# Delta-rule chunks 2 to 7 take their key products from DRAM instead of recomputing them on the tensor engine

A Trainium2 kernel in raw Bass, reviewed for correctness before it was run.

## The reference

~~~python
import math
import jax, jax.numpy as jnp
from jax import lax
import numpy as np
D_MODEL = 1024
BATCH = 1
SEQ = 1024
DEPTH = 1
D_MIX = D_MODEL
A_GROUPS = 8
A_GROUP_DIM = 64
A_WIDTH = A_GROUPS * A_GROUP_DIM
A_CONV = 3
DN_HEADS = 4
DN_HEAD_DIM = 128
DN_WIDTH = DN_HEADS * DN_HEAD_DIM
DN_CONV = 4
CHUNK = 64
D_FF = 2816
FF_CONV = 3
P_IN = 3 * A_WIDTH + 4 * DN_WIDTH + 2 * DN_HEADS
N_MOD = 6
EPS = 1e-6
kernel_name = "hybrid_shortconv_gdn_convffn_adaln"
def rmsnorm(x, w):
    xf = x.astype(jnp.float32)
    y = xf * lax.rsqrt(jnp.mean(xf * xf, axis=-1, keepdims=True) + EPS)
    return (y * w.astype(jnp.float32)).astype(x.dtype)
def l2norm(x):
    xf = x.astype(jnp.float32)
    return xf * lax.rsqrt(jnp.sum(xf * xf, axis=-1, keepdims=True) + EPS)
def causal_dwconv(x, w):
    width, ch = w.shape
    return lax.conv_general_dilated(
        x, w[:, None, :].astype(x.dtype), window_strides=(1,), padding=[(width - 1, 0)],
        dimension_numbers=('NWC', 'WIO', 'NWC'), feature_group_count=ch)
def to_chunks(t):
    b, l, h = t.shape[:3]
    t = t.reshape(b, l // CHUNK, CHUNK, h, *t.shape[3:])
    return jnp.moveaxis(t, 3, 1)
def gated_delta_rule(q, k, v, g, beta):
    b, l, h, dk = q.shape
    dv = v.shape[-1]
    q, k, v, g, beta = (to_chunks(t) for t in (q * dk ** -0.5, k, v, g, beta))
    g = jnp.cumsum(g, axis=-1)
    pos = jnp.arange(CHUNK)
    causal = pos[:, None] >= pos[None, :]
    strict = pos[:, None] > pos[None, :]
    gdiff = jnp.where(causal, g[..., :, None] - g[..., None, :], 0.0)
    decay = jnp.where(causal, jnp.exp(gdiff), 0.0)
    k_beta = k * beta[..., None]
    lower = jnp.where(strict, jnp.einsum('bhncd,bhnsd->bhncs', k_beta, k) * decay, 0.0)
    rhs = jnp.concatenate([v * beta[..., None], k_beta * jnp.exp(g)[..., None]], axis=-1)
    sol = lax.linalg.triangular_solve(lower, rhs, left_side=True, lower=True, unit_diagonal=True)
    u, w = sol[..., :dv], sol[..., dv:]
    intra = jnp.where(causal, jnp.einsum('bhncd,bhnsd->bhncs', q, k) * decay, 0.0)
    q_dec = q * jnp.exp(g)[..., None]
    k_dec = k * jnp.exp(g[..., -1:] - g)[..., None]
    chunk_decay = jnp.exp(g[..., -1])
    def step(state, inp):
        u_i, w_i, q_i, k_i, a_i, cd_i = inp
        v_new = u_i - jnp.einsum('bhcd,bhde->bhce', w_i, state)
        o_i = jnp.einsum('bhcd,bhde->bhce', q_i, state) + jnp.einsum('bhcs,bhse->bhce', a_i, v_new)
        state = state * cd_i[..., None, None] + jnp.einsum('bhcd,bhce->bhde', k_i, v_new)
        return state, o_i
    xs = tuple(jnp.moveaxis(t, 2, 0) for t in (u, w, q_dec, k_dec, intra, chunk_decay))
    state0 = jnp.zeros((b, h, dk, dv), jnp.float32)
    _, o = lax.scan(step, state0, xs)
    return jnp.transpose(o, (1, 0, 3, 2, 4)).reshape(b, l, h, dv)
def setup_inputs(seed: int = 0) -> dict:
    key = jax.random.key(seed)
    ks = jax.random.split(key, 20)
    f32 = jnp.float32
    def nrm(k, shape, s):
        return jax.random.normal(k, shape, f32) * s
    def gain(k, shape):
        return 1.0 + 0.02 * jax.random.normal(k, shape, f32)
    dt = jnp.exp(jax.random.uniform(ks[10], (DEPTH, DN_HEADS), f32, math.log(1e-3), math.log(1e-1)))
    return {
        'x': nrm(ks[0], (BATCH, SEQ, D_MODEL), 1.0),
        'c': nrm(ks[1], (BATCH, D_MODEL), 1.0),
        'ada_w': nrm(ks[2], (DEPTH, D_MODEL, N_MOD * D_MODEL), 0.5 * D_MODEL ** -0.5),
        'ada_b': nrm(ks[3], (DEPTH, N_MOD * D_MODEL), 0.02),
        'norm1_w': gain(ks[4], (DEPTH, D_MODEL)),
        'w_in': nrm(ks[5], (DEPTH, D_MODEL, P_IN), D_MODEL ** -0.5),
        'conv_a_w': nrm(ks[6], (DEPTH, A_CONV, A_WIDTH), A_CONV ** -0.5),
        'norm_a_w': gain(ks[7], (DEPTH, A_WIDTH)),
        'conv_qkv_w': nrm(ks[8], (DEPTH, DN_CONV, 3 * DN_WIDTH), DN_CONV ** -0.5),
        'a_log': jnp.log(jax.random.uniform(ks[9], (DEPTH, DN_HEADS), f32, 1.0, 16.0)),
        'dt_bias': dt + jnp.log(-jnp.expm1(-dt)),
        'norm_dn_w': gain(ks[11], (DEPTH, DN_HEAD_DIM)),
        'w_out': nrm(ks[12], (DEPTH, D_MIX, D_MODEL), D_MIX ** -0.5),
        'norm2_w': gain(ks[13], (DEPTH, D_MODEL)),
        'w_up': nrm(ks[14], (DEPTH, D_MODEL, 2 * D_FF), D_MODEL ** -0.5),
        'conv_ff_w': nrm(ks[15], (DEPTH, FF_CONV, 2 * D_FF), FF_CONV ** -0.5),
        'w_down': nrm(ks[16], (DEPTH, D_FF, D_MODEL), D_FF ** -0.5),
        'norm_f_w': gain(ks[17], (D_MODEL,)),
    }
def reference(x, c, ada_w, ada_b, norm1_w, w_in, conv_a_w, norm_a_w, conv_qkv_w, a_log,
              dt_bias, norm_dn_w, w_out, norm2_w, w_up, conv_ff_w, w_down, norm_f_w):
    b, l, _ = x.shape
    cut = np.cumsum([A_WIDTH, A_WIDTH, A_WIDTH, 3 * DN_WIDTH, DN_WIDTH, DN_HEADS]).tolist()
    c_act = jax.nn.silu(c)
    for i in range(DEPTH):
        mod = (c_act @ ada_w[i] + ada_b[i])[:, None, :]
        sh1, sc1, gt1, sh2, sc2, gt2 = jnp.split(mod, N_MOD, axis=-1)
        h = rmsnorm(x, norm1_w[i]) * (1.0 + sc1) + sh1
        p = h @ w_in[i]
        a_b, a_c, a_x, qkv, z, beta_logit, alpha = jnp.split(p, cut, axis=-1)
        ya = a_b * causal_dwconv(a_c * a_x, conv_a_w[i])
        ya = rmsnorm(ya.reshape(b, l, A_GROUPS, A_GROUP_DIM),
                     norm_a_w[i].reshape(A_GROUPS, A_GROUP_DIM)).reshape(b, l, A_WIDTH)
        qkv = jax.nn.silu(causal_dwconv(qkv, conv_qkv_w[i]))
        q, k, v = jnp.split(qkv.reshape(b, l, 3 * DN_HEADS, DN_HEAD_DIM), 3, axis=2)
        beta = jax.nn.sigmoid(beta_logit.astype(jnp.float32))
        g = -jnp.exp(a_log[i].astype(jnp.float32)) * jax.nn.softplus(
            alpha.astype(jnp.float32) + dt_bias[i].astype(jnp.float32))
        o = gated_delta_rule(l2norm(q), l2norm(k), v.astype(jnp.float32), g, beta).astype(x.dtype)
        o = rmsnorm(o, norm_dn_w[i]) * jax.nn.silu(z.reshape(b, l, DN_HEADS, DN_HEAD_DIM))
        yb = o.reshape(b, l, DN_WIDTH)
        y = jnp.concatenate([ya, yb], axis=-1) @ w_out[i]
        x = x + gt1 * y
        h = rmsnorm(x, norm2_w[i]) * (1.0 + sc2) + sh2
        gate, up = jnp.split(causal_dwconv(h @ w_up[i], conv_ff_w[i]), 2, axis=-1)
        x = x + gt2 * ((jax.nn.silu(gate) * up) @ w_down[i])
    return rmsnorm(x, norm_f_w)
_drawn_inputs = setup_inputs
def setup_inputs(seed=0):
    import zlib
    import numpy as np
    out = dict(_drawn_inputs(seed))
    spreads = {}
    factors = {'norm1_w': 6.676,
     'norm_a_w': 8.0,
     'a_log': 3.026,
     'norm_dn_w': 8.0,
     'norm2_w': 8.0,
     'norm_f_w': 2.887}
    for name, (base, spread) in spreads.items():
        noise = np.random.default_rng([zlib.crc32(name.encode()), seed]).standard_normal(out[name].shape)
        drawn = base * np.exp(spread * noise) if base else spread * noise
        out[name] = __import__('jax').numpy.asarray(drawn.astype(out[name].dtype))
    for name, factor in factors.items():
        out[name] = (out[name] * factor).astype(out[name].dtype)
    return out
~~~

## The kernel before

This version passed the check below.

Parts that the change does not touch are left out, as marked.

~~~python
import math
from contextlib import ExitStack
import concourse.bass as bass
from concourse import mybir
F32 = mybir.dt.float32
F32R = mybir.dt.float32r
ALU = mybir.AluOpType
ACT = mybir.ActivationFunctionType
AX_X = mybir.AxisListType.X
P = 128
KIB = 1024
BANK = 512
def ds(start, n):
    return bass.ds(start, n)
def build_program(nc, x, c, ada_w, ada_b, norm1_w, w_in, conv_a_w, norm_a_w, conv_qkv_w, a_log,
                  dt_bias, norm_dn_w, w_out, norm2_w, w_up, conv_ff_w, w_down, norm_f_w, out):
    L, D = x.shape[1], x.shape[2]
    DFF = w_down.shape[1]
    AW = conv_a_w.shape[2]
    DNW = conv_qkv_w.shape[2] // 3
    NH = a_log.shape[1]
    KT = D // P
    TT = L // P
    AT = AW // P
    FT = DFF // P
    NMOD = ada_b.shape[1] // D
    EPS = 1e-6
    GROUP = 64
    LEVELS = 7
    SUB = 32
    NB = P // SUB
    assert (L, D, AT, NH, DNW) == (1024, 1024, 4, 4, NH * P) and FT % 2 == 0
    ctx = ExitStack()
    with ctx:
# ... lines 35 to 61 left out
        B_LEVELS = list(range(int(math.log2(SUB)), LEVELS))
        LB = len(B_LEVELS)
        mask_built = sb("mask_built", o_w + 52 * KIB, [LB, P])
        NA_ROWS = KT * 3 + NMOD * KT + AT + 1 + 3 * AT
        NB_ROWS = 4 * 3 * NH + 2 * FT
        NC_ROWS = 2 * 2 * FT
# ... lines 68 to 107 left out
        WSLOTS = 3
# ... lines 109 to 123 left out
        egb = dn("egb", 1)
        dec = dn("dec", 2)
        gate_bc = dn("gate_bc", 3)
        rr = dn("rr", 4)
        vc = dn("vc", 5)
        um_done = dn("um_done", 6)
        kd = [dn("kd_0", 15), dn("kd_1", 7)]
        lt = dn("lt", 8, 2)
        tm = dn("tm", 10, 2)
        um = dn("um", 12, 2)
# ... lines 134 to 156 left out
        HOP = [4, 2, 4, P]
# ... lines 158 to 177 left out
        RING = 6
        SPLIT_AT = [64, 16, 0, 144, 32, 48]
        RAW_W_AT = [136, 192, 196, 76, 112, 116]
        RAW_A_AT = [140, 142, 28, 30, 120, 122]
# ... lines 182 to 188 left out
        act_dram = nc.dram_tensor("act_dram", [FT, P, L], F32).ap()
        gate_dram = nc.dram_tensor("gate_dram", [2, D], F32).ap()
        grid_dram = nc.dram_tensor("grid_dram", [2, NH * TT, P], F32).ap()
        kk_dram = nc.dram_tensor("kk_dram", [NH, TT, (P + 1) * P], F32).ap()
        inv_dram = nc.dram_tensor("inv_dram", [NH, TT, NB, SUB, SUB], F32).ap()
        ps = ctx.enter_context(nc.psum_tensor("ps", [P, 8, BANK], F32))
# ... lines 195 to 197 left out
        def sem(name):
            return ctx.enter_context(nc.semaphore(name))
        def sems(name, count):
            return [sem(f"{name}{n}") for n in range(count)]
        class s:
# ... lines 203 to 218 left out
            wo_raw_in = sem("wo_raw_in")
            dn_kc = sem("dn_kc")
            dn_vc = sem("dn_vc")
            dn_over = sem("dn_over")
# ... lines 223 to 292 left out
            dn_kt = sem("dn_kt")
            dn_a = sem("dn_a")
            dn_rr = sem("dn_rr")
            dn_dec = sem("dn_dec")
            dn_fall = sem("dn_fall")
            kk_early = sem("kk_early")
            dn_o_copied = sem("dn_o_copied")
            dn_t1 = sem("dn_t1")
# ... lines 301 to 332 left out
            dn_t_b = sem("dn_t_b")
            dn_kk = sem("dn_kk")
            dn_s = sem("dn_s")
            dn_vn = sem("dn_vn")
# ... lines 337 to 352 left out
        C_NA = C_ADAB + NMOD * KT
        C_DN = C_NA + AT
        C_CA = C_DN + 1
# ... lines 356 to 358 left out
        UNITS = 2 * KT
        TH = TT // 2
        M2, LO2 = UNITS, UNITS // 2
        TURN_BANKS = 5
        BA_BANK = [7, 0]
# ... lines 364 to 370 left out
        AX, AC, AB, K, Q, V, Z = range(7)
        NPOS = 7
        W_BASE = [2 * AW, AW, 0, 3 * AW + DNW, 3 * AW, 3 * AW + 2 * DNW, 3 * AW + 3 * DNW]
        W_SLOT = [0, 1, 2, 0, 1, 2, 1]
        USES = [W_SLOT.count(n) for n in range(WSLOTS)]
        T_BANK = [0, 2, 0, 2, 0, 2, 0]
        KK_BANK = 6
        LAST = [AX, K, Q, V, AC, AB, Z]
        LAST_BANK = [0, 2, 0, 2, 0, 2, 6]
        ADA_AFTER = {AX: [0], AC: [1], AB: [2], K: [3], Q: [4, 5], V: [6, 7]}
# ... lines 381 to 384 left out
            return j * USES[slot] + W_SLOT[:pos].count(slot) + 1
        def x_in(tt):
            return s.x_in[tt // 2]
        def raw_in(slot):
            return s.w_raw_in[slot]
        def nth(pos, j):
            return j * NPOS + pos + 1
        def slot_free(pos, j):
            before = [p for p in range(pos) if W_SLOT[p] == W_SLOT[pos]]
            if before:
                return nth(before[-1], j)
            last = max(p for p in range(NPOS) if W_SLOT[p] == W_SLOT[pos])
            return nth(last, j) - NPOS if pos == AX else j * NPOS
        (A_MASK, A_LT0, A_LT, A_ATT, A_KD) = range(1, 6)
        A_STEPS = A_KD
        B_STEPS = 3 * LB - 1
        (L_GRID, L_TAKEN, L_DIFF, L_MASKED, L_EXP, L_SCALED, L_CLEAR, L_IDENT, L_LOWER) = range(1, 10)
        L_DONE = L_LOWER + 2 * (SUB - 1)
        (M_GRID, M_GATES) = (16, 32)
        M_KK_IN = M_GATES + 16
        M_INV_OUT = M_KK_IN + 16
        M_INV_FIRST = M_INV_OUT + 16
        E_KK_OUT = 16 * NH
        E_INV_REST = E_KK_OUT + 16 * NH
        def wait_reuse(engine, sem, value):
            if not (isinstance(value, int) and value <= 0):
                engine.wait_ge(sem, value)
        def halves(ap, lev):
            b = 1 << lev
            return ap.rearrange("p h (a t n) -> p t (h a) n", t=2, n=b)
        def compact(ap, lev):
            return ap.rearrange("p (a n) -> p a n", n=1 << lev)
        def wo_part(k):
            return wo_split[k // 2][:, k % 2, :, :]
        def wo_raw_of(k):
            return h_room[:, ds(k, 1), :, 1, :].rearrange("p a t n -> p (a t) n")
        def osq(hd):
            return osq_room[:, hd, :, :] if hd < 2 else h_room[:, hd - 2, :, 1, :]
        PRODUCTS = (1, 6, 5, 7, 2, 3, 4)
        PRODUCTS_FIRST = (1, 2, 3, 6, 5, 7, 4)
        SPLITS = (1, 5, 7, 2, 6, 3, 4)
        SUMS = (5, 6, 7, 3)
        W_UNIT = {1: 12, 2: 13, 3: 11, 4: 0, 5: 9, 6: 8, 7: 10}
        ROWS2 = (0, 1, 4, 2, 5, 3, 6, 7)
        A_BANK, B_BANK, C_BANK, FIRST_BANK, GATE_BANK, UP_BANK = 2, 0, 1, 3, 4, 6
        def product_done(f, op):
            return 7 * f + (PRODUCTS_FIRST if f == 0 else PRODUCTS).index(op) + 1
        def split_done(f, op):
            return 7 * f + (PRODUCTS_FIRST if f == 0 else SPLITS).index(op) + 1
# ... lines 434 to 453 left out
        H_LATE = (3, 7, 6, 5, 4)
        H_LO = (7, 3, 6, 4)
# ... lines 456 to 471 left out
        STEPS = 2 * FT
        GROUPED = 4
        SLOT_FREED = (1, 5, 7, 2, 4, 4)
        RAW_FREED = (None, None, 5, 5, 3, 3)
        SUM_STEPS = 6
        TILE_BANK = (3, 2, 1, 0, 4, 5, 6, 7)
        SPLIT_HERE = 4
# ... lines 479 to 482 left out
        def _(sp):
# ... lines 484 to 510 left out
            def wait(sem, value):
                sp.wait_ge(sem, value)
                if not isinstance(value, int):
                    sp.sem_inc(s.sp_past_wait, 1)
            def load_w(pos, j):
                slot = W_SLOT[pos]
                columns = win_v[:, :, W_BASE[pos]:W_BASE[pos] + NH * P][:, :, ds(j * P, P)]
                if pos == AX and isinstance(j, int) and j == 0:
                    sp.wait_ge(s.cols_ready, 3)
                else:
                    wait(s.w_lo_done, slot_free(pos, j))
                sp.dma_start(w_raw[:, slot, :, :],
                             columns).then_inc(raw_in(slot), 16)
            def load_ada(b, j):
                first = GT1 * P + (j * 8 + b) * P
                if b < 2:
                    wait(s.ada_mm, j)
                else:
                    wait(s.ada_summed, j * 8 + b - 1)
                sp.dma_start(ada_raw[:, b % 2, :, :],
                             ada_v[:, :, ds(first, P)]).then_inc(
                                 s.ada_in[b % 2], 16)
            def load_gates(n):
                wait_reuse(sp, s.dn_egb, n)
                wait_reuse(sp, s.dn_dec, n)
                sp.dma_start(gate_bc[:, :, :], grid_dram[0].rearrange("(a h t) n -> a h t n", a=1, t=TT)[:, :, n, :]
                             .to_broadcast([P, NH, P])).then_inc(s.dn_gb, 16)
            def projection_loads(j):
                for pos in range(1, NPOS):
                    load_w(pos, j)
                    for b in ADA_AFTER[pos - 1]:
                        load_ada(b, j)
                load_w(AX, j + 1)
            def load_last(i):
                j, slot = NH - 1, W_SLOT[i]
                first = W_BASE[LAST[i]] + j * P
                sp.wait_ge(s.w_lo_done, slot_free(i, j))
                sp.dma_start(w_raw[:, slot, :, :], win_v[:, :, first:first + P]).then_inc(raw_in(slot), 16)
            def store_kk(hd):
                sp.wait_ge(s.kk_copied, hd + 1)
                sp.dma_start(kk_dram[hd, :, 0:P * P].rearrange("n (r c) -> r n c", c=P),
                             kk_rows[:, :, :]).then_inc(s.kk_early, 16)
            def load_kk():
                blocks = kk_dram.rearrange("h n (b e) -> (h n b) e", e=SUB * P + SUB)
                sp.dma_start(kk_lanes[:, 0, :, :],
                             blocks[:, 0:SUB * P].rearrange("l (r c) -> l r c", c=P)[:, :, 0:SUB]
                             ).then_inc(s.diag_moved, 16)
            def last_loads():
                j = NH - 1
                load_last(1)
                load_last(2)
                load_ada(0, j)
# ... lines 563 to 585 left out
                load_gates(0)
                sp.wait_ge(s.kk_early, E_KK_OUT)
                sp.wait_ge(s.diag_moved, M_GATES)
                load_kk()
                load_gates(1)
            load_w(AX, 0)
            sp.wait_ge(s.norm_lo, LO2)
            sp.wait_ge(s.norm_lo_odd, UNITS // 2)
            sp.wait_ge(s.ba_mm, UNITS)
            with sp.Fori(0, NH - 1) as j:
                projection_loads(j)
            last_loads()
            sp.wait_ge(s.lane_step, L_DONE)
            sp.dma_start(inv_dram.rearrange("(m h) n b r c -> (h n b) m (r c)", m=1),
                         inv_lanes[:, :, :, :].rearrange("p m r c -> p m (r c)")).then_inc(s.diag_moved, 16)
            sp.wait_ge(s.diag_moved, M_INV_OUT)
            sp.wait_ge(s.masks_ready, 2)
            inv_v = inv_dram.rearrange("h n b c i -> (b c) h n i")
            sp.dma_start(inv_rows[:, :, 0, :], inv_v[:, :, 0, :]).then_inc(s.diag_moved, 16)
            for hd in range(NH):
                sp.dma_start(inv_rows[:, hd, 1:TT, :], inv_v[:, hd, 1:TT, :]).then_inc(s.kk_early, 16)
            sp.wait_ge(s.mod_taken, NH)
            for n, column in enumerate((GT1, GT2)):
                sp.dma_start(gate_dram[n].rearrange("(k p) -> p k", p=P), mod[:, column:column + KT],
                             allow_slow_non_contiguous=True).then_inc(s.rows_moved, 16)
            sp.wait_ge(s.tile_mm, NH * NPOS)
            def load_w_out(first):
                for k in range(first, first + KT // 2):
                    sp.dma_start(wo_raw_of(k), wout_v[:, k, :].rearrange("p (a n) -> p a n", n=BANK)
                                 ).then_inc(s.wo_raw_in, 16)
            load_gates(2)
            sp.wait_ge(s.ada_mm, NH)
            sp.wait_ge(s.rows_moved, 32)
            sp.wait_ge(s.ya_norm, NH)
            sp.dma_start(gate_row[:, :], gate_dram[0].rearrange("(a n) -> a n", a=1).to_broadcast([P, D])
                         ).then_inc(s.rows_moved, 16)
            load_w_out(0)
            load_gates(3)
            sp.wait_ge(s.wo_raw_in, 16 * KT // 2)
            load_w_out(KT // 2)
            for n in range(4, TT):
                load_gates(n)
            for tt in range(0, TT, 2):
                sp.wait_ge(*((s.dn_kc, TT) if tt < TH else (s.dn_vc, TT)))
                sp.dma_start(x2[:, tt:tt + 2, :], x_pairs[:, tt:tt + 2, :]).then_inc(x_in(tt), 16)
            sp.wait_ge(s.out_mm, 2 * TT)
            def load_up(f):
                raw, arrived = w_up_raw[f % 2], s.up_raw_in[f % 2]
                if f == 1:
                    sp.wait_ge(s.out_mm, 4 * TT)
                if f >= 2:
                    sp.wait_ge(s.up_lo, 7 * (f - 1))
                sp.dma_start(raw[:, 0:2, :, :].rearrange("p a k n -> p (a k) n"),
                             wup_v[:, :, f * P:(f + 1) * P]).then_inc(arrived, 16)
                sp.dma_start(raw[:, 2:4, :, :].rearrange("p a k n -> p (a k) n"),
                             wup_v[:, :, DFF + f * P:DFF + (f + 1) * P]).then_inc(arrived, 16)
            def store_act(f):
                sp.wait_ge(s.act_ready, f + 1)
                sp.dma_start(act_dram[f], cg[:, :]).then_inc(s.act_out, 16)
            def load_down(n):
                th, f = n // FT, n % FT
                if n == 0:
                    sp.wait_ge(s.up_lo, 7 * (FT - 1))
                elif n == 1:
                    sp.wait_ge(s.up_lo, 7 * FT)
                elif n < RING:
                    sp.wait_ge(s.prod_mm, product_done(FT - 1, RAW_FREED[n]))
# ... lines 653 to 680 left out
            for n in range(RING, STEPS):
                load_down(n)
                if n >= FT + 8 and n < FT + 8 + TH:
                    store_out(n - FT - 8)
            for tt in range(TH, TT):
# ... lines 686 to 688 left out
        def _(pool):
# ... lines 690 to 794 left out
            last_round()
            def dn_a(n, slot):
                wait_reuse(pool, s.dn_r, n - 1)
                pool.wait_ge(s.dn_egb, n + 1)
                pool.wait_ge(s.dn_kc, n + 1)
                pool.tensor_tensor(kg[:, slot, :, :], kc[:, :, :], egb[:, :, :], ALU.mult).then_inc(s.dn_kg, 1)
                wait_reuse(pool, s.dn_o, n - 1)
# ... lines 802 to 819 left out
            pool.wait_ge(s.q_norm, NH)
            dn_a(0, 0)
            dn_a(1, 1)
            ya_lo(0)
            pool.wait_ge(s.rows_moved, 48)
# ... lines 825 to 830 left out
            with pool.Fori(0, TT // 2 - 1) as i:
                dn_a(2 * i + 2, 0)
                ya_lo(i + 1)
                dn_a(2 * i + 3, 1)
                gate_w_out(2 * i + 2)
                gate_w_out(2 * i + 3)
# ... lines 837 to 841 left out
            def h_lo(tt, op):
                i = tt % TH
                pool.wait_ge(s.norm_hi, norm2_top(tt, op))
                if op == 3 and tt < TT - 1:
                    pool.wait_ge(s.h_sum, SUM_STEPS * i + 5)
                full = h_raw(op, i) if tt < TH else h11(i) if op == 3 else h_full(op, i)
# ... lines 848 to 884 left out
            for n in range(1, TT):
                before = ROWS2[n - 1]
                if n >= 2 and ROWS2[n - 2] >= TH:
                    norm2_lo(ROWS2[n - 2])
                if before < TH:
# ... lines 890 to 914 left out
        def _(act):
            def wait(sem, value):
                act.wait_ge(sem, value)
                if not isinstance(value, int):
                    act.sem_inc(s.act_past_wait, 1)
            def proj_hi(pos, j, free=None):
# ... lines 921 to 970 left out
            def falls(n):
                wait_reuse(act, s.dn_a, (n - 1) * A_STEPS + A_ATT)
                if isinstance(n, int) and n == 0:
                    act.wait_ge(s.gate_step, 14)
# ... lines 975 to 977 left out
                act.wait_ge(s.dn_fall, NH * (n + 1))
                act.activation(dec[:, :, :], dec[:, :, :], ACT.Exp, scale=-1.0).then_inc(s.dn_dec, 1)
            def take_keys(n):
                wait_reuse(act, s.dn_kt, n)
                wait_reuse(act, s.dn_kg, n)
                act.activation(kc[:, :, :], k_t[:, :, ds(n * P, P)], ACT.Copy).then_inc(s.dn_kc, 1)
            def squares_of(store, j, n):
                act.activation(sq_hi[:, :], flat(store, j), ACT.Square).then_inc(s.sq_hi_done, 1)
            def proj_round(j):
# ... lines 987 to 1001 left out
                wait(s.conv_step, 11 * j + 5)
                act.activation(flat(k_t, j), flat(k_t, j), ACT.Silu).then_inc(s.silu_done, 1)
                wait(s.silu_done, 3 * j + 1)
                wait(s.ya_norm, j + 1)
# ... lines 1006 to 1027 left out
            def copy_kk(hd):
                wait(s.kk_mm, hd + 1)
                wait_reuse(act, s.kk_early, 16 * hd)
                act.activation(kk_rows[:, :, :].rearrange("p t n -> p (t n)"),
                               bank(KK_BANK, 2), ACT.Copy).then_inc(s.kk_copied, 1)
            def last_round():
# ... lines 1034 to 1044 left out
                wait(s.conv_step, conv + 3)
                act.activation(flat(k_t, j), flat(k_t, j), ACT.Silu).then_inc(s.silu_done, 1)
                wait(s.silu_done, silus + 1)
                wait(s.q_norm, j)
# ... lines 1049 to 1083 left out
            def spread(n, slot):
                if isinstance(n, int) and n == 0:
                    act.wait_ge(s.diag_moved, M_INV_FIRST)
                else:
                    act.wait_ge(s.kk_early, E_INV_REST)
                act.wait_ge(s.masks_ready, 1)
                wait_reuse(act, s.dn_b, (n - 1) * B_STEPS)
# ... lines 1091 to 1163 left out
            dn_step(TT, 0, False, True, True)
            wait(s.dn_a, TT * A_STEPS)
            wait(s.dn_kg, TT)
            wait(s.dn_qd, TT)
# ... lines 1168 to 1266 left out
            for n in range(1, TT):
# ... lines 1268 to 1271 left out
                norm2_scale(n)
                if n >= 2 and ROWS2[n - 2] >= TH:
                    norm2_stage(ROWS2[n - 2])
                if before < TH:
# ... lines 1276 to 1359 left out
            for n in range(4, STEPS):
                down_top(n)
                if n >= FT + 4 and n < FT + 4 + TH:
                    final_square(n - FT - 4)
            for tt in range(TH, TT):
                final_square(tt)
        @block.vector
        def _(dve):
# ... lines 1368 to 1405 left out
            for u in range(UNITS + 2):
                k = u % KT
                if u < UNITS:
# ... lines 1409 to 1415 left out
                    dve.tensor_scalar(hf[:, k, :], bank(2 + u % TURN_BANKS), scale1[:, k:k + 1],
                                      mod[:, SH1 + k:SH1 + k + 1], ALU.mult, ALU.add).then_inc(s.norm_hf, 1)
                if u >= 2 and u % 2:
                    v = u - 2
                    dve.wait_ge(s.norm_hi, v + 1)
# ... lines 1421 to 1460 left out
            def conv4(j, dst, src, kind):
                col = C_QKV + kind * NH + j
                place = (1, 0, 2)[kind]
                steps = 11 * j + 2 + 3 * place
                dve.wait_ge(s.conv_tapped, 4 * j + 2 + place)
                conv_tap(dst, src, col_b[:, ds(col + 2 * 3 * NH, 1)], 1, s.conv_step)
                dve.wait_ge(s.conv_step, steps + 1)
                conv_tap(dst, src, col_b[:, ds(col + 3 * NH, 1)], 2, s.conv_step)
                dve.wait_ge(s.conv_step, steps + 2)
                conv_tap(dst, src, col_b[:, ds(col, 1)], 3, s.conv_step)
            def squares_lo(store, j, n):
                dve.wait_ge(*((s.ya_raw, j + 1), (s.silu_done, 3 * j + 1), (s.silu_done, 3 * j + 2))[n])
                dve.wait_ge(*((s.q_norm, j), (s.ya_norm, j + 1), (s.k_norm, j + 1))[n])
                dve.tensor_tensor(sq[:, :], flat(store, j), flat(store, j), ALU.mult).then_inc(s.sq_raw, 1)
                dve.wait_ge(s.sq_raw, 3 * j + n + 1)
                dve.wait_ge(s.sq_hi_done, 3 * j + n + 1)
                dve.tensor_tensor(sq_lo[:, :], sq[:, :], sq_hi[:, :].bitcast(F32),
                                  ALU.subtract).then_inc(s.sq_ready, 1)
            def chunk_mask(n):
                dve.wait_ge(s.dn_dec, n + 1)
                dve.tensor_tensor(dec[:, :, :], dec[:, :, :],
                                  causal[:, :].unsqueeze(1).to_broadcast([P, NH, P]), ALU.mult).then_inc(s.dn_a, 1)
            def chunk_product(n, slot):
                dve.wait_ge(s.dn_a, n * A_STEPS + A_MASK)
                dve.wait_ge(s.dn_kk, n + 1)
                dve.tensor_tensor(lt[:, slot, :, :], bank(1, 1, P), dec[:, :, :], ALU.mult).then_inc(s.dn_a, 1)
            def chunk_lower(n, slot):
                dve.wait_ge(s.dn_a, n * A_STEPS + A_LT0)
                dve.tensor_tensor(lt[:, slot, :, :], lt[:, slot, :, :],
                                  beta[:, ds(n, 1), :].rearrange("p a h -> p (a h)").unsqueeze(2)
                                  .to_broadcast([P, NH, P]), ALU.mult).then_inc(s.dn_a, 1)
            def lane_gates():
                dve.wait_ge(s.diag_moved, M_GATES)
                dve.wait_ge(s.w_lo_done, nth(3, NH - 1))
                gates = gate_lanes[:, 0, :, :]
                dve.tensor_tensor(lower_lanes[:, :, :, :], gates.unsqueeze(2).to_broadcast([P, 1, SUB, SUB]),
                                  gates.unsqueeze(3).to_broadcast([P, 1, SUB, SUB]),
                                  ALU.subtract).then_inc(s.lane_step, 1)
            def lane_beta():
                dve.wait_ge(s.lane_step, L_EXP)
                dve.tensor_tensor(lower_lanes[:, :, :, :], lower_lanes[:, :, :, :],
                                  gate_lanes[:, 1, :, :].unsqueeze(3).to_broadcast([P, 1, SUB, SUB]),
                                  ALU.mult).then_inc(s.lane_step, 1)
            def lane_identity():
                dve.wait_ge(s.lane_step, L_SCALED)
                dve.wait_ge(s.w_lo_done, nth(5, NH - 1))
                dve.memset(inv_lanes[:, :, :, :], 0.0).then_inc(s.lane_step, 1)
                dve.wait_ge(s.lane_step, L_CLEAR)
                dve.memset(inv_lanes[:, :, :, :].rearrange("p m r c -> p m (r c)")[:, :, ::SUB + 1],
                           1.0).then_inc(s.lane_step, 1)
# ... lines 1511 to 1527 left out
            def proj_round(j):
# ... lines 1529 to 1538 left out
                squares_lo(a_t, j, 0)
                conv4(j, flat(k_t, j), bank(T_BANK[K], 2), 1)
                dve.wait_ge(s.stat_rs, 3 * j + 1)
                dve.scalar_tensor_tensor(out=flat(a_t, j), in0=flat(a_t, j), scalar=col_a[:, ds(C_NA + j, 1)],
                                         in1=sq[:, :], op0=ALU.mult, op1=ALU.mult).then_inc(s.ya_norm, 1)
                squares_lo(k_t, j, 1)
                conv4(j, flat(q_t, j), bank(T_BANK[Q], 2), 0)
                conv4(j, flat(v_t, j), bank(T_BANK[V], 2), 2)
                dve.wait_ge(s.stat_rs, 3 * j + 2)
                dve.tensor_tensor(flat(k_t, j), flat(k_t, j), sq[:, :], ALU.mult).then_inc(s.k_norm, 1)
                squares_lo(q_t, j, 2)
                dve.wait_ge(s.ada_mm, j + 1)
# ... lines 1551 to 1583 left out
            def last_round():
                j = NH - 1
                gates_taken()
                last_conv4(flat(k_t, j), bank(LAST_BANK[1], 2), 1, 0)
                dve.wait_ge(s.silu_done, 3 * j + 1)
                last_squares(k_t, 0, sq, sq_lo, sq_hi)
                lane_gates()
                last_conv4(flat(q_t, j), bank(LAST_BANK[2], 2), 0, 1)
                dve.wait_ge(s.stat_rs, 3 * j + 1)
                dve.tensor_tensor(flat(k_t, j), flat(k_t, j), sq[:, :], ALU.mult).then_inc(s.k_norm, 1)
                dve.wait_ge(s.silu_done, 3 * j + 2)
                dve.wait_ge(s.k_norm, NH)
# ... lines 1596 to 1643 left out
            def chunk_scores(n, slot):
                dve.wait_ge(s.dn_kt, n + 1)
                wait_reuse(dve, s.dn_o, n - 1)
                dve.tensor_tensor(att[:, slot, :, :], bank(2, 1, P), dec[:, :, :], ALU.mult).then_inc(s.dn_a, 1)
            def chunk_keys(n, slot):
                wait_reuse(dve, s.dn_s, n - 1)
                dve.tensor_tensor(kd[slot][:, :, :], bank(3, 1, P), key_decay[:, :, ds(n, 1)].to_broadcast([P, NH, P]),
                                  ALU.mult).then_inc(s.dn_a, 1)
            def new_values(n):
                dve.wait_ge(s.dn_v, n + 1)
# ... lines 1654 to 1662 left out
            def dn_step(n, slot, a, b, c):
# ... lines 1664 to 1675 left out
                if b:
                    level_b(n - 1, 1 - slot, 1, "P")
                if c and not (isinstance(n, int) and n == TT + 1):
                    new_state(n - 2)
                if b:
# ... lines 1681 to 1880 left out
            for n in range(SPLIT_HERE, STEPS):
                down_act_lo(n)
                if n == FT + 1:
                    for tile in range(TT):
                        drain_down(tile)
                if n >= FT + 4 and n < FT + 4 + TH:
                    final_rows(n - FT - 4)
            for tt in range(TH, TT):
# ... lines 1889 to 1894 left out
        def _(pe):
            def three_pass(dst, pairs, first=True, last=True, onto=False):
                for n, (a_hi, a_lo, b_hi, b_lo) in enumerate(pairs):
                    pe.matmul(dst, a_hi, b_hi, start=(first and n == 0), stop=False, skip_group_check=onto)
                    pe.matmul(dst, a_hi, b_lo, start=False, stop=False, skip_group_check=onto)
                    mm = pe.matmul(dst, a_lo, b_hi, start=False, stop=(last and n == len(pairs) - 1),
                                   skip_group_check=onto)
                return mm
# ... lines 1903 to 1962 left out
            def kk_blocks(hd):
# ... lines 1964 to 1971 left out
                for n in range(TT):
                    keys = k_t[:, hd, n * P:(n + 1) * P]
                    mm = pe.matmul(dst[:, n, :], keys, keys, start=True, stop=True)
                mm.then_inc(s.kk_mm, 1)
# ... lines 1976 to 2076 left out
            def level_b(n, slot, index, part):
                done = n * B_STEPS + 3 * index
                if part == "P":
                    if index == 0:
                        pe.wait_ge(s.dn_t1_copied, n + 1)
                        pe.wait_ge(s.dn_a, n * A_STEPS + A_LT)
                    else:
                        pe.wait_ge(s.dn_b, done)
                    level_p(lt[:, slot, :, :], tm[:, slot, :, :], 4, s.dn_p_b)
                else:
                    pe.wait_ge(s.dn_b, done + 1)
                    level_t(B_LEVELS[index], um[:, slot, :, :], pm_b, 5, s.dn_t_b)
            def key_products(n):
                pe.wait_ge(s.dn_kc, n + 1)
                wait_reuse(pe, s.dn_a, (n - 1) * A_STEPS + A_LT0)
                heads(bank(1, 1, P), kc, kc, s.dn_kk)
            def scores(n):
                wait_reuse(pe, s.dn_a, n * A_STEPS)
                heads(bank(2, 1, P), kc, q_t[:, :, ds(n * P, P)])
            def keys_turned():
# ... lines 2097 to 2105 left out
            def opening():
# ... lines 2107 to 2109 left out
                pe.wait_ge(s.cx_ready, NH)
                key_products(0)
                last_units(6, 13, 3)
                pe.wait_ge(s.ya_raw, NH)
# ... lines 2114 to 2119 left out
                level_b(0, 0, 0, "T")
                key_products(1)
                scores(1)
                keys_turned()
                level_b(0, 0, 1, "P")
                pe.wait_ge(s.z_taken[0], NH)
                pe.wait_ge(s.z_taken[1], NH)
                statistic(3 * NH - 1, group_ones_r, sq_hi_end, sq_lo_end, KK_BANK)
                inverse_turned(1, 1)
                level_b(0, 0, 1, "T")
                pe.wait_ge(s.stat_ln, 3 * NH)
            def dn_step(n, slot, a, b, c):
                if b:
                    level_b(n - 1, 1 - slot, 0, "P")
                if c:
                    pe.wait_ge(s.dn_vc, n - 1)
                    pe.wait_ge(s.dn_kg, n - 1)
                    pe.wait_ge(s.dn_st, NH * (n - 1))
                    for hd in range(NH):
                        pe.transpose(bank(6, 1, P)[:, hd, :], vc[:, hd, :], ident[:, :])
                        mm = pe.matmul(bank(6, 1, P)[:, hd, :], kg[:, slot, hd, :], st[:, hd, :],
                                       start=False, stop=True, skip_group_check=True)
                    mm.then_inc(s.dn_r, 1)
                if b:
                    level_b(n - 1, 1 - slot, 0, "T")
                if a:
                    key_products(n)
                if c:
                    pe.wait_ge(s.dn_rr, n - 1)
                    wait_reuse(pe, s.dn_o_copied, n - 2)
                    pe.wait_ge(s.dn_b, (n - 1) * B_STEPS)
                    pe.wait_ge(s.dn_um_copied, n - 1)
                    heads(bank(7, 1, P), um_done, rr, s.dn_v)
                if a:
                    scores(n)
                    keys_turned()
                    inverse_turned(n, slot)
                if c:
                    pe.wait_ge(s.dn_vn, n - 1)
                    pe.wait_ge(s.dn_qd, n - 1)
                    for hd in range(NH):
                        pe.matmul(bank(7, 1, P)[:, hd, :], st[:, hd, :], qd[:, slot, hd, :], start=True, stop=False)
                        mm = pe.matmul(bank(7, 1, P)[:, hd, :], vn[:, hd, :], att[:, slot, hd, :],
                                       start=False, stop=True)
                    mm.then_inc(s.dn_o, 1)
                if b:
                    level_b(n - 1, 1 - slot, 1, "P")
                if c and not (isinstance(n, int) and n == TT + 1):
                    heads(bank(6, 1, P), kd[slot][:, :, :], vn, s.dn_s)
                if b:
                    level_b(n - 1, 1 - slot, 1, "T")
# ... lines 2171 to 2176 left out
            def out_tile(n):
# ... lines 2178 to 2181 left out
                if n == 0:
                    pe.wait_ge(s.dn_a, TT * A_STEPS)
                    pe.wait_ge(s.wo_lo, 3)
                    pe.wait_ge(s.ya_lo, AT)
# ... lines 2186 to 2209 left out
            for n in range(2 * TT):
                out_tile(n)
                for hd in stat_after.get(n, []):
                    out_stat(hd)
            def product(f, op, dst, onto):
                pe.wait_ge(s.up_lo, split_done(f, op))
                mm = three_pass(bank(dst), [(w_op(op)[:, 0, k, :], w_op(op)[:, 1, k, :],
# ... lines 2217 to 2224 left out
            def mlp_first():
                pe.wait_ge(s.norm_lo, norm2_low(TH - 1, 1))
                pe.wait_ge(s.x2_out, 4 * TT - 1)
                product(0, 1, A_BANK, False)
                turn2(TT - 1)
                pe.wait_ge(s.norm_lo, norm2_low(TH - 1, 2))
                pe.wait_ge(s.p1_kept, 1)
                product(0, 2, A_BANK, True)
                pe.wait_ge(s.x2_out, 4 * TT)
                pe.wait_ge(s.norm_lo, norm2_low(TT - 1, 3))
                product(0, 3, FIRST_BANK, False)
                pe.wait_ge(s.norm_lo, norm2_low(TT - 1, 6))
                product(0, 6, B_BANK, False)
                pe.wait_ge(s.h_sum, SUM_STEPS * TH)
                product(0, 5, C_BANK, False)
                pe.wait_ge(s.u2_kept, 1)
                product(0, 7, B_BANK, True)
                pe.wait_ge(s.norm_lo, norm2_low(TT - 1, 4))
                pe.wait_ge(s.u3_kept, 1)
                product(0, 4, B_BANK, True)
            def mlp_tile(f):
                pe.wait_ge(s.c11_out, f)
                product(f, 1, A_BANK, False)
                pe.wait_ge(s.c21_out, f)
                product(f, 6, B_BANK, False)
                pe.wait_ge(s.c12_out, f)
                pe.wait_ge(s.c22_out, f)
                product(f, 5, C_BANK, False)
                pe.wait_ge(s.u2_kept, f + 1)
                product(f, 7, B_BANK, True)
                pe.wait_ge(s.p1_kept, f + 1)
                product(f, 2, A_BANK, True)
                pe.wait_ge(s.c22_out, f + 1)
                product(f, 3, C_BANK, True)
                pe.wait_ge(s.u3_kept, f + 1)
                product(f, 4, B_BANK, True)
            mlp_first()
            for f in range(1, FT):
# ... lines 2263 to 2276 left out
            def down_end(th):
                for tile in range(TT):
                    for n in range(FT - GROUPED, FT):
                        mm = down_tile(th * FT + n, tile, False, n == FT - 1)
                        if tile == TT - 1 and n < FT - 1:
                            mm.then_inc(s.down_mm, 1)
                    mm.then_inc(s.down_tile_mm, 1)
# ... lines 2284 to 2309 left out
_INS = ['x', 'c', 'ada_w', 'ada_b', 'norm1_w', 'w_in', 'conv_a_w', 'norm_a_w', 'conv_qkv_w', 'a_log',
        'dt_bias', 'norm_dn_w', 'w_out', 'norm2_w', 'w_up', 'conv_ff_w', 'w_down', 'norm_f_w']
def kernel(**inputs):
# ... lines 2313 to 2318 left out
    for name in _INS:
        a = _np.ascontiguousarray(inputs[name])
        arrays[f"in_{name}_dram"] = a
        args.append(nc.dram_tensor(f"in_{name}_dram", a.shape, _mybir.dt.from_np(a.dtype), kind="ExternalInput").ap())
    shape = inputs['x'].shape
    args.append(nc.dram_tensor("out_0_dram", shape, _mybir.dt.float32, kind="ExternalOutput").ap())
# ... lines 2325 to 2328 left out
~~~

## The change

The products of each chunk's keys with themselves are already computed by `kk_blocks` and stored in `kk_dram` for the diagonal-block inversion. This version reuses them: from chunk 2 on, the sync queue loads the stored product into the columns of `k_t` whose keys have already been copied to `kc`. The vector engine forms `lt` from that copy rather than from PSUM bank 1. This removes `key_products(n)` from the steady-state `dn_step` on the tensor engine, and a wait keeps the later `x2` loads away from `k_t` until the last product has been read.

~~~diff
--- before.py
+++ after.py
@@ -405,8 +405,9 @@
         M_INV_OUT = M_KK_IN + 16
         M_INV_FIRST = M_INV_OUT + 16
         E_KK_OUT = 16 * NH
         E_INV_REST = E_KK_OUT + 16 * NH
+        E_KK_LEFT = E_INV_REST
         def wait_reuse(engine, sem, value):
             if not (isinstance(value, int) and value <= 0):
                 engine.wait_ge(sem, value)
         def halves(ap, lev):
@@ -534,8 +535,12 @@
                 wait_reuse(sp, s.dn_egb, n)
                 wait_reuse(sp, s.dn_dec, n)
                 sp.dma_start(gate_bc[:, :, :], grid_dram[0].rearrange("(a h t) n -> a h t n", a=1, t=TT)[:, :, n, :]
                              .to_broadcast([P, NH, P])).then_inc(s.dn_gb, 16)
+            def load_chunk_kk(n):
+                sp.wait_ge(s.dn_kc, n - 1)
+                sp.dma_start(k_t[:, :, (n - 2) * P:(n - 1) * P],
+                             kk_dram[:, n, 0:P * P].rearrange("h (r c) -> r h c", c=P)).then_inc(s.kk_early, 16)
             def projection_loads(j):
                 for pos in range(1, NPOS):
                     load_w(pos, j)
                     for b in ADA_AFTER[pos - 1]:
@@ -612,9 +617,11 @@
             def load_w_out(first):
                 for k in range(first, first + KT // 2):
                     sp.dma_start(wo_raw_of(k), wout_v[:, k, :].rearrange("p (a n) -> p a n", n=BANK)
                                  ).then_inc(s.wo_raw_in, 16)
+            load_chunk_kk(2)
             load_gates(2)
+            load_chunk_kk(3)
             sp.wait_ge(s.ada_mm, NH)
             sp.wait_ge(s.rows_moved, 32)
             sp.wait_ge(s.ya_norm, NH)
             sp.dma_start(gate_row[:, :], gate_dram[0].rearrange("(a n) -> a n", a=1).to_broadcast([P, D])
@@ -623,9 +630,11 @@
             load_gates(3)
             sp.wait_ge(s.wo_raw_in, 16 * KT // 2)
             load_w_out(KT // 2)
             for n in range(4, TT):
+                load_chunk_kk(n)
                 load_gates(n)
+            sp.wait_ge(s.dn_a, (TT - 1) * A_STEPS + A_LT0)
             for tt in range(0, TT, 2):
                 sp.wait_ge(*((s.dn_kc, TT) if tt < TH else (s.dn_vc, TT)))
                 sp.dma_start(x2[:, tt:tt + 2, :], x_pairs[:, tt:tt + 2, :]).then_inc(x_in(tt), 16)
             sp.wait_ge(s.out_mm, 2 * TT)
@@ -1481,10 +1490,15 @@
                 dve.tensor_tensor(dec[:, :, :], dec[:, :, :],
                                   causal[:, :].unsqueeze(1).to_broadcast([P, NH, P]), ALU.mult).then_inc(s.dn_a, 1)
             def chunk_product(n, slot):
                 dve.wait_ge(s.dn_a, n * A_STEPS + A_MASK)
-                dve.wait_ge(s.dn_kk, n + 1)
-                dve.tensor_tensor(lt[:, slot, :, :], bank(1, 1, P), dec[:, :, :], ALU.mult).then_inc(s.dn_a, 1)
+                if isinstance(n, int) and n < 2:
+                    dve.wait_ge(s.dn_kk, n + 1)
+                    product = bank(1, 1, P)
+                else:
+                    dve.wait_ge(s.kk_early, E_KK_LEFT + 16 * (n - 1))
+                    product = k_t[:, :, ds((n - 2) * P, P)]
+                dve.tensor_tensor(lt[:, slot, :, :], product, dec[:, :, :], ALU.mult).then_inc(s.dn_a, 1)
             def chunk_lower(n, slot):
                 dve.wait_ge(s.dn_a, n * A_STEPS + A_LT0)
                 dve.tensor_tensor(lt[:, slot, :, :], lt[:, slot, :, :],
                                   beta[:, ds(n, 1), :].rearrange("p a h -> p (a h)").unsqueeze(2)
@@ -2141,10 +2155,8 @@
                                        start=False, stop=True, skip_group_check=True)
                     mm.then_inc(s.dn_r, 1)
                 if b:
                     level_b(n - 1, 1 - slot, 0, "T")
-                if a:
-                    key_products(n)
                 if c:
                     pe.wait_ge(s.dn_rr, n - 1)
                     wait_reuse(pe, s.dn_o_copied, n - 2)
                     pe.wait_ge(s.dn_b, (n - 1) * B_STEPS)
~~~

## The check

The check is the build for the chip, then a run in the instruction-level simulator with its race detector on. The run must end, and the outputs must be finite and agree with the reference within bounds. The ways it can end:

A. it passes
B. a data race: two accesses to the same memory (SBUF, PSUM or DRAM) that nothing orders, a PSUM bank conflict among them
C. a semaphore race: a wait that different increments can meet, or an increment or clear that is not ordered with a wait and can change what the wait sees
D. deadlock or hang: instructions wait on each other for ever, whether the build finds the cycle, the simulator stops, or the run times out
E. NaN or inf turns up in an output or on the way
F. wrong values: finite, but they differ from the reference by more than the check allows
G. a read of memory that was never written or still holds another tile's data, or an access out of bounds
H. the build refuses the kernel: no space, an operand or instruction that the hardware rules do not allow, or a check of the builder such as low-precision accumulation
I. the chip stops the program with an error

## The review, before the run

**Layout and values: safe.** `store_kk` writes `"n (r c) -> r n c"` per head. `load_chunk_kk` reads `kk_dram[:, n, 0:P*P]` as `"h (r c) -> r h c"`, so partition r, head h and column c match what `bank(1, 1, P)` held. The sync queue has already passed `sp.wait_ge(s.kk_early, E_KK_OUT)`, so all four stores have landed. `k_t` appears to be plain F32, so the HWDGE load should need no cast.

**k_t reuse: safe.** Chunk n lands in columns (n-2)·P after `dn_kc >= n-1`, which means `take_keys(n-2)` has finished. The older reads by `kk_blocks` are covered through `kk_copied`. Each column block is loaded once. The `x2` overlay waits for `dn_a >= 7*5+2 = 37`, which is `chunk_product(7)`.

**Progress: safe.** `load_chunk_kk(3)` needs `dn_kc >= 2`, which needs `dn_kt` and `dn_kg` at 1. Neither depends on a later sync DMA in the visible code. `load_gates(n)` needs chunk n-1's gates, which were loaded earlier.

**kk_early totals: right.** Four stores give 64 and four `inv_rows` loads give 128. Loads 2 to 7 then give 144 to 224, and `E_KK_LEFT + 16 * (n - 1)` is 144 for n=2 and 224 for n=7.

**kk_early ordering: not closed.** Correct totals are not enough when several DMAs on one semaphore can be in flight. The Trainium skill's "DMA: Bandwidth & Descriptors" page says each DMA raises its semaphore piecemeal from up to 16 engines. A later DMA's early increments can therefore satisfy a wait meant for an earlier one, and sharing a queue does not order completion.

- First boundary: `spread(n)` for n >= 1 waits for `E_INV_REST` = 128, meant to cover the four `inv_rows[:, hd, 1:TT, :]` loads. After issuing those, the sync queue waits only on `mod_taken`, `tile_mm` and, in `load_chunk_kk(2)`, `dn_kc >= 1`. None of these visibly implies that `kk_early` reached 128.
  - `take_keys(0)` feeds `key_products(0)`, which the opening runs ahead of the last projection units and of `inverse_turned(1, 1)`.
  - So 64 + 48 + 16 from load 2 also makes 128 while one `inv_rows` load is unfinished.
- Second boundary: `chunk_product(2)` waits for 144. Load 3 needs `dn_kc >= 2` plus `dn_egb` and `dn_dec` at 2 from `load_gates(2)`. None of these follows from the vector engine's wait for 144, so loads 2 and 3 may overlap and mix their counts.
- The same gap repeats each step. Load n needs chunk n-2's keys taken, not chunk n-1's product consumed.

Elsewhere the kernel appears to avoid this pattern on purpose. It waits for `wo_raw_in` at 64 before the second half of `load_w_out`, and for `M_GATES` before `load_kk`. `load_gates` waits for its previous consumers. The new loads have no such wait and no semaphore of their own.

**kc on the tensor engine: doubtful.** `key_products(n)` also carried `pe.wait_ge(s.dn_kc, n + 1)`. `scores(n)` has only `wait_reuse(pe, s.dn_a, n * A_STEPS)`, which speaks of chunk n-1, yet it reads `kc`. From n=2 on, the order after `take_keys(n)` survives only through another wait, such as `dn_vc` or `dn_rr`, if the scalar engine's step order provides it. Those lines are not shown. If it does not, the scalar write and the tensor read of `kc` race. This would show in step 2, after the first semaphore boundary.

**PSUM: safe.** Bank 1 loses a steady-state writer and reader together, and chunks 0 and 1 keep `dn_kk`.

The least trusted place is the reuse of `kk_early` across the `inv_rows` loads and successive `load_chunk_kk` calls.

A 0.14, B 0.20, C 0.58, D 0.01, E 0.01, F 0.03, G 0.01, H 0.02, I 0.00

Forecast: C

## The result

The version failed with a semaphore race.

~~~text
SemaphoreRace: Activation (I-2242) waits for semaphore $211 kk_early >= 128, which can be met by SP (I-445) (incremented it to 80), SP (I-446) (incremented it to 96), SP (I-447) (incremented it to 112), SP (I-448) (incremented it to 128) and also by SP (I-446) (incremented it to 96), SP (I-447) (incremented it to 112), SP (I-448) (incremented it to 128), SP (I-454) (incremented it to 144): on hardware the wait may pass after either.
~~~

## The repair

A later version passed the same check. Against the failing version:

~~~diff
--- before.py
+++ after.py
@@ -400,19 +400,19 @@
         B_STEPS = 3 * LB - 1
         (L_GRID, L_TAKEN, L_DIFF, L_MASKED, L_EXP, L_SCALED, L_CLEAR, L_IDENT, L_LOWER) = range(1, 10)
         L_DONE = L_LOWER + 2 * (SUB - 1)
         (M_GRID, M_GATES) = (16, 32)
         M_KK_IN = M_GATES + 16
         M_INV_OUT = M_KK_IN + 16
         M_INV_FIRST = M_INV_OUT + 16
         E_KK_OUT = 16 * NH
         E_INV_REST = E_KK_OUT + 16 * NH
-        E_KK_LEFT = E_INV_REST
+        E_KK_LEFT = 2
         def wait_reuse(engine, sem, value):
             if not (isinstance(value, int) and value <= 0):
                 engine.wait_ge(sem, value)
         def halves(ap, lev):
             b = 1 << lev
             return ap.rearrange("p h (a t n) -> p t (h a) n", t=2, n=b)
         def compact(ap, lev):
             return ap.rearrange("p (a n) -> p a n", n=1 << lev)
         def wo_part(k):
@@ -533,19 +533,19 @@
                                  s.ada_in[b % 2], 16)
             def load_gates(n):
                 wait_reuse(sp, s.dn_egb, n)
                 wait_reuse(sp, s.dn_dec, n)
                 sp.dma_start(gate_bc[:, :, :], grid_dram[0].rearrange("(a h t) n -> a h t n", a=1, t=TT)[:, :, n, :]
                              .to_broadcast([P, NH, P])).then_inc(s.dn_gb, 16)
             def load_chunk_kk(n):
                 sp.wait_ge(s.dn_kc, n - 1)
                 sp.dma_start(k_t[:, :, (n - 2) * P:(n - 1) * P],
-                             kk_dram[:, n, 0:P * P].rearrange("h (r c) -> r h c", c=P)).then_inc(s.kk_early, 16)
+                             kk_dram[:, n, 0:P * P].rearrange("h (r c) -> r h c", c=P)).then_inc(s.dn_kk, 16)
             def projection_loads(j):
                 for pos in range(1, NPOS):
                     load_w(pos, j)
                     for b in ADA_AFTER[pos - 1]:
                         load_ada(b, j)
                 load_w(AX, j + 1)
             def load_last(i):
                 j, slot = NH - 1, W_SLOT[i]
                 first = W_BASE[LAST[i]] + j * P
@@ -612,18 +612,19 @@
             sp.wait_ge(s.mod_taken, NH)
             for n, column in enumerate((GT1, GT2)):
                 sp.dma_start(gate_dram[n].rearrange("(k p) -> p k", p=P), mod[:, column:column + KT],
                              allow_slow_non_contiguous=True).then_inc(s.rows_moved, 16)
             sp.wait_ge(s.tile_mm, NH * NPOS)
             def load_w_out(first):
                 for k in range(first, first + KT // 2):
                     sp.dma_start(wo_raw_of(k), wout_v[:, k, :].rearrange("p (a n) -> p a n", n=BANK)
                                  ).then_inc(s.wo_raw_in, 16)
+            sp.wait_ge(s.dn_a, A_STEPS + A_LT0)
             load_chunk_kk(2)
             load_gates(2)
             load_chunk_kk(3)
             sp.wait_ge(s.ada_mm, NH)
             sp.wait_ge(s.rows_moved, 32)
             sp.wait_ge(s.ya_norm, NH)
             sp.dma_start(gate_row[:, :], gate_dram[0].rearrange("(a n) -> a n", a=1).to_broadcast([P, D])
                          ).then_inc(s.rows_moved, 16)
             load_w_out(0)
@@ -1489,19 +1490,19 @@
                 dve.wait_ge(s.dn_dec, n + 1)
                 dve.tensor_tensor(dec[:, :, :], dec[:, :, :],
                                   causal[:, :].unsqueeze(1).to_broadcast([P, NH, P]), ALU.mult).then_inc(s.dn_a, 1)
             def chunk_product(n, slot):
                 dve.wait_ge(s.dn_a, n * A_STEPS + A_MASK)
                 if isinstance(n, int) and n < 2:
                     dve.wait_ge(s.dn_kk, n + 1)
                     product = bank(1, 1, P)
                 else:
-                    dve.wait_ge(s.kk_early, E_KK_LEFT + 16 * (n - 1))
+                    dve.wait_ge(s.dn_kk, E_KK_LEFT + 16 * (n - 1))
                     product = k_t[:, :, ds((n - 2) * P, P)]
                 dve.tensor_tensor(lt[:, slot, :, :], product, dec[:, :, :], ALU.mult).then_inc(s.dn_a, 1)
             def chunk_lower(n, slot):
                 dve.wait_ge(s.dn_a, n * A_STEPS + A_LT0)
                 dve.tensor_tensor(lt[:, slot, :, :], lt[:, slot, :, :],
                                   beta[:, ds(n, 1), :].rearrange("p a h -> p (a h)").unsqueeze(2)
                                   .to_broadcast([P, NH, P]), ALU.mult).then_inc(s.dn_a, 1)
             def lane_gates():
                 dve.wait_ge(s.diag_moved, M_GATES)
~~~

## Which parts matter

Each of these was run through the same check:

- the repair without its part at lines 1498 to 1498 (from `dve.wait_ge(s.kk_early, E_KK_LEFT + 16 * (n - 1))`) of the failing version: passed the check
- only the part of the repair at lines 542 to 542 (from `kk_dram[:, n, 0:P * P].rearrange("h (r c) -> r h c", c=P)).then_inc(s.`) of the failing version: failed with a semaphore race ("SemaphoreRace: DVE (I-4212) waits for semaphore $247 dn_kk >= 2, which can be met by SP (I-454) (incremented it to 17) and also by SP (I-459) (incremented it to 34): on hardware the wait may pass after either.")
- only the part of the repair at lines 621 to 621 (from `load_chunk_kk(2)`) of the failing version: failed with a semaphore race ("SemaphoreRace: SP (I-455) increments semaphore 211:kk_early from 128 to 144 and is not ordered after Activation (I-2243)'s wait for it >= 128, which can be met by SP (I-445) (incremented it to 80), SP (I-446) (incremented it to 96), SP (I-447) (incremented it to 112), SP (I-448) (incremented it to 128) and also by SP (I-446) (incremented it to 96), SP (I-447) (incremented it to 112), SP (I-448) (incremented it to 128) and this update: on hardware the wait may pass after either.")
- the repair without its part at lines 409 to 409 (from `E_KK_LEFT = E_INV_REST`) of the failing version: deadlocked ("DeadlockException: Deadlock detected! / simulate(): machine quiescent with 5 timeline(s) still parked — deadlock: /   core 0 I-11586: parked on SemWait { wait: SyncWait { sync_type: semaphore, id: 171, ant_name: Some("dn_o"), wait_mode: sem_ge_reg, wait_value: None, wait_reg: Some("Activation_tmp_2286") }, receive_overhead_ns: 4 }")
- the repair without its part at lines 542 to 542 (from `kk_dram[:, n, 0:P * P].rearrange("h (r c) -> r h c", c=P)).then_inc(s.`) of the failing version: failed with a semaphore race ("SemaphoreRace: SP (I-455) increments semaphore 211:kk_early from 128 to 144 and is not ordered after Activation (I-2243)'s wait for it >= 128, which can be met by SP (I-445) (incremented it to 80), SP (I-446) (incremented it to 96), SP (I-447) (incremented it to 112), SP (I-448) (incremented it to 128) and also by SP (I-446) (incremented it to 96), SP (I-447) (incremented it to 112), SP (I-448) (incremented it to 128) and this update: on hardware the wait may pass after either.")
- the repair without its part at lines 621 to 621 (from `load_chunk_kk(2)`) of the failing version: failed with a semaphore race ("SemaphoreRace: DVE (I-4212) waits for semaphore $247 dn_kk >= 2, which can be met by SP (I-454) (incremented it to 17) and also by SP (I-459) (incremented it to 34): on hardware the wait may pass after either.")

## Why

**Fault.** The new line `...rearrange("h (r c) -> r h c", c=P)).then_inc(s.kk_early, 16)` adds a third use to `kk_early`. The four `store_kk` stores take it from 0 to 64. The four loads `inv_rows[:, hd, 1:TT, :]` take it to 128. The six chunk loads then take it from 128 to 224.

`spread(n)` for n >= 1 waits for `E_INV_REST` = 128. Before this change 128 was the final total, so it could only mean that all eight DMAs had finished. With a ninth increment in reach, it no longer does.

**Order of events.** The sync instructions count out exactly:
- I-445 to I-448 are the four `inv_rows` loads.
- I-449 waits on `mod_taken`, I-450 and I-451 are the two `gate_dram` stores, and I-452 waits on `tile_mm`.
- I-453 waits on `dn_kc`, and I-454 is `load_chunk_kk(2)`.

None of these waits holds load 2 until the Activation wait has passed. The value 128 can be 64 + 4·16 from the `inv_rows` loads. It can also be 64 + 3·16 + 16, with load 2 standing in for I-445. Those are the two sets in the message.

**What the repair does.**
- Line 542 moves the chunk loads to `dn_kk`. `kk_early` then ends at 128 again, so the wait needs all eight DMAs. The repair without this part fails with the same kind of race on `kk_early`.
- Line 621 adds `sp.wait_ge(s.dn_a, A_STEPS + A_LT0)`, that is `dn_a >= 7`, so `chunk_product(1)` has finished and its wait for `dn_kk >= 2` is past. Without it, load 2 can take `dn_kk` from 1 to 17 while the vector engine waits for 2. That run's message names load 2 (to 17) and load 3, I-459 (to 34), as two ways to meet the wait. Line 621 alone does not help, because the increment of `kk_early` from 128 to 144 is still unordered with the Activation wait.
- Line 409 sets `E_KK_LEFT = 2`. `dn_kk` reaches 2 + 6·16 = 98 at most. With the old base, `chunk_product(2)` would wait for 144, and the run without this line deadlocks. The one parked instruction printed waits on `dn_o`, which fits a chain stalled behind the vector engine.
- Line 1498 moves the vector wait to `dn_kk`, with targets 18 to 98. The check passes without it. In that variant the waits ask `kk_early` for 18 to 98, all at or below 128, so they name no chunk load.

Lines 409, 542 and 621 together are therefore enough for the check. For the reported race they are a cure, because the extra increments are gone from `kk_early` and ordered after the earlier wait on `dn_kk`.

**Not settled.** The runs do not say why the variant without line 1498 passes. In code order each `load_chunk_kk(n)` stands ahead of `load_gates(n)` on the same queue. The checker may take order from there, but no run shows it. That pass does not prove the vector read safe, and line 1498 is the only printed wait that names the loads.

Loads 2 and 3 still share `dn_kk`. Load 3 can be issued before the vector engine's wait for 18 has passed. The check accepts this, and no run separates that point.

## On a chip

It could do harm: `spread` could pass while part of an `inv_rows` load is still missing and use stale bytes, giving wrong values without an error. This rests on the Trainium skill's "DMA: Bandwidth & Descriptors" page, which reports stale reads on trn2 when two DMAs in flight share one semaphore. The same page asks for a dedicated semaphore that is 0 at its first DMA, which `dn_kk` in the repair is not. This kernel was not run on a chip.

## The review in hindsight

The review was right, and the deciding step was to separate totals from ordering: "So 64 + 48 + 16 from load 2 also makes 128 while one `inv_rows` load is unfinished." That is the second set in the tool's message, reached by listing the waits between the `inv_rows` loads and load 2.

Two further suspicions were not borne out by the check. The "second boundary", loads 2 and 3 mixing their counts, survives in the repaired version in the same form on `dn_kk`, and that version passes. It is still a fair doubt for a chip, but no run names it at that wait: the runs that name loads 2 and 3 together do so for the wait for 2. The `kc` doubt drew on the removed `pe.wait_ge(s.dn_kc, n + 1)`. The repair leaves `scores` and the removal alone and passes, so the check found no race there.

## What to carry to other kernels

When a DMA is added to a semaphore that already has waiters, take each existing wait and ask whether its value can still be made up only from the DMAs it was meant for. A wait for the final total loses that property as soon as a later increment can arrive before the DMAs it was meant for have all finished. Moving the increments to another semaphore raises the same question there: as the partial runs show, the move also needed an order after the old wait and a new base value. That was enough for the check; no run shows that it is enough on a chip, where loads in flight together still share the semaphore.
